# A change to a kernel

A Trainium2 kernel in raw Bass. Each change is traced through the code before it is run; then its result is given, and at the end why.

## The inputs

From the reference program:

~~~python
D_MODEL = 1024
BATCH = 1
SEQ = 256
DEPTH = 1
DEC_BATCH = 1
DEC_SEQ = 1024
PAST_LEN = 512
GRID_W = 64
HEAD_DIM = 64
ATTN_SCALE = HEAD_DIM ** -0.5
EPS = 1e-6
NA_HEADS = 8
NA_WIDTH = NA_HEADS * HEAD_DIM
NA_KH = 8
NA_KW = 16
NA_QCB = 16
NA_KCB = 32
NA_NCB = GRID_W // NA_QCB
WA_Q_HEADS = 8
WA_KV_HEADS = 2
WA_GROUP = WA_Q_HEADS // WA_KV_HEADS
WA_WIDTH = WA_Q_HEADS * HEAD_DIM
WA_KV_WIDTH = WA_KV_HEADS * HEAD_DIM
WINDOW = 128
WA_BLOCK = 128
ROPE_HALF = HEAD_DIM // 2
ROPE_BASE = 10000.0
IN_SPLITS = (NA_WIDTH, NA_WIDTH, NA_WIDTH, NA_WIDTH,
             WA_WIDTH, WA_KV_WIDTH, WA_KV_WIDTH, WA_WIDTH,
             D_MODEL, D_MODEL)
D_IN = 4 * NA_WIDTH + 2 * WA_WIDTH + 2 * WA_KV_WIDTH + 2 * D_MODEL
kernel_name = "hybrid_natten_swa_diffusion_step"
_drawn_inputs = setup_inputs
def setup_inputs(seed: int = 0) -> dict:
    key = jax.random.key(seed)
    ks = jax.random.split(key, 20)
    f32 = jnp.float32
    nrm = lambda k, shp, s: jax.random.normal(k, shp, f32) * s
    return {
        "x_prompt": nrm(ks[0], (BATCH, SEQ, D_MODEL), 1.0),
        "x_sample": nrm(ks[1], (DEC_BATCH, DEC_SEQ, D_MODEL), 1.0),
        "cache_a_k": nrm(ks[2], (DEC_BATCH, DEPTH, PAST_LEN, NA_HEADS, HEAD_DIM), 1.0),
        "cache_a_v": nrm(ks[3], (DEC_BATCH, DEPTH, PAST_LEN, NA_HEADS, HEAD_DIM), 1.0),
        "cache_b_k": nrm(ks[4], (DEC_BATCH, DEPTH, PAST_LEN, WA_KV_HEADS, HEAD_DIM), 1.0),
        "cache_b_v": nrm(ks[5], (DEC_BATCH, DEPTH, PAST_LEN, WA_KV_HEADS, HEAD_DIM), 1.0),
        "c": nrm(ks[6], (DEC_BATCH, D_MODEL), 1.0),
        "c_ctx": nrm(ks[7], (D_MODEL,), 1.0),
        "w_ada": nrm(ks[8], (DEPTH, D_MODEL, 3 * D_MODEL), D_MODEL ** -0.5),
        "b_ada": nrm(ks[9], (DEPTH, 3 * D_MODEL), 0.02),
        "w_in": nrm(ks[10], (DEPTH, D_MODEL, D_IN), D_MODEL ** -0.5),
        "rpb_a": nrm(ks[11], (DEPTH, NA_HEADS, 2 * NA_KH - 1, 2 * NA_KW - 1), 0.1),
        "sink_b": nrm(ks[12], (DEPTH, WA_Q_HEADS), 0.5),
        "w_br_a": nrm(ks[13], (DEPTH, NA_WIDTH, D_MODEL), NA_WIDTH ** -0.5),
        "w_br_b": nrm(ks[14], (DEPTH, WA_WIDTH, D_MODEL), WA_WIDTH ** -0.5),
        "w_out": nrm(ks[15], (DEPTH, D_MODEL, D_MODEL), D_MODEL ** -0.5),
        "final_norm_g": 1.0 + nrm(ks[16], (D_MODEL,), 0.02),
    }
def setup_inputs(seed=0):
    import zlib
    import numpy as np
    out = dict(_drawn_inputs(seed))
    spreads = {}
    factors = {'cache_a_k': 3.364,
     'cache_a_v': 3.015,
     'cache_b_k': 3.808,
     'cache_b_v': 3.406,
     'rpb_a': 64.0,
     'sink_b': 28.856,
     'final_norm_g': 8.197}
    for name, (base, spread) in spreads.items():
        noise = np.random.default_rng([zlib.crc32(name.encode()), seed]).standard_normal(out[name].shape)
        drawn = base * np.exp(spread * noise) if base else spread * noise
        out[name] = __import__('jax').numpy.asarray(drawn.astype(out[name].dtype))
    for name, factor in factors.items():
        out[name] = (out[name] * factor).astype(out[name].dtype)
    return out
~~~

## The kernel

This version passes the check below. Parts that the changes do not touch are left out, as marked.

~~~python
from contextlib import ExitStack
import numpy as np
import concourse.bass as bass
from concourse import mybir
F32 = mybir.dt.float32
F32R = mybir.dt.float32r
ALU = mybir.AluOpType
ACT = mybir.ActivationFunctionType
AX = mybir.AxisListType
P = 128
D = 1024
KD = D // P
LAT, PROMPT = 1024, 256
TOK = LAT + PROMPT
PAST = 512
HD = 64
GRID_W = 64
ROWS = LAT // GRID_W
NA_HEADS, NA_KH, NA_KW = 8, 8, 16
CB = 8
CW = GRID_W // CB
HALF_ROWS = ROWS // 2
BLOCKS = LAT // P
EDGE = 2 * P
WINDOW = 128
NB = 3 * P
SW = PAST + NB
PAIRS = 4
# ... lines 29 to 36 left out
UNITS = [(0, 0, 512), (0, 512, 384), (0, 896, 384), (1, 0, 384), (1, 384, 384), (1, 768, 512),
         (2, 0, 384), (2, 384, 384), (2, 768, 256), (2, 1024, 256)]
NU = len(UNITS)
# ... lines 40 to 48 stand in the diff
            mm = eng.matmul(out, lhs(a, k), rhs(b, k), start=(k == 0 and i == 0), stop=(k == n_k - 1 and i == 2))
    return mm
def front(nc, io, block, left, right, right_later, ident, scol, hm, wv, wkb, wt, wraw, craw, w_in, w_hi, w_lo):
    def sem(name):
        return nc.alloc_semaphore(name=name)
    ccol, bcol, modf, ss, rms, rstd, epsc = left["ccol"], left["bcol"], left["modf"], left["ss"], left["rms"], left["rstd"], left["epsc"]
    x1, x2, h32, pick = left["x1"], left["x2"], left["h32"], left["pick"]
    wada, x0 = right["wada"], right["x0"]
# ... lines 57 to 68 left out
    HW = VH * HD // 2
# ... lines 70 to 77 left out
    SPLIT = [(0, k) for k in (1, 3, 5, 7)] + [(1, k) for k in (1, 3, 5, 6)]
    ENDS = [7, 6]
# ... lines 80 to 83 left out
        sem(n) for n in ("silu_done", "scl_done", "mod_hi", "mod_lo", "ada_used", "mod_mm", "mod_row", "mod_col", "mod_ready"))
    sq_done, rms_done, rstd_done, xn_done, xt_done = (
        sem(n) for n in ("sq_done", "rms_done", "rstd_done", "xn_done", "xt_done"))
    h_done, hi_done, lo_done, wv_hi, wv_lo, wk_hi, wk_lo = (
        sem(n) for n in ("h_done", "hi_done", "lo_done", "wv_hi", "wv_lo", "wk_hi", "wk_lo"))
    k_mm, k_raw, k_swp, k_cos, k_sin, k_rot, k_hi, k_lo, k_copy = (
        sem(n) for n in ("k_mm", "k_raw", "k_swp", "k_cos", "k_sin", "k_rot", "k_hi", "k_lo", "k_copy"))
# ... lines 91 to 101 left out
    def released(eng, n):
        half, k = n // KD, n % KD
        if (half, k) in SPLIT:
# ... lines 105 to 120 left out
    def _(sp):
# ... lines 122 to 214 left out
    def _(pool):
        pool.memset(scol[:, :, 2:4], 0.0).then_inc(const_set, 1)
        pool.memset(epsc[:, :], EPS).then_inc(const_set, 1)
        pool.memset(pick[:, :], 0.0).then_inc(const_set, 1)
        pool.wait_ge(const_set, 3)
        pool.memset(pick[:, 0:1], 1.0).then_inc(const_set, 1)
        pool.memset(pick[:, 3:4], 1.0).then_inc(const_set, 1)
    @block.tensor
    def _(pe):
        def modulation(half, k):
            n = (SHIFT, SCALE)[half] + k
            end = k == ENDS[half]
            if (half, k) in SPLIT:
                j = SPLIT.index((half, k))
                pe.wait_ge(mod_lo, j + 1)
                for c in range(2):
                    for part in range(2):
                        mm = pe.matmul(v_ps[0:4, 2 * half + c, :], scl[:, k, :], mod_part(j, part)[:, c * 512:(c + 1) * 512],
# ... lines 233 to 235 left out
            else:
                ring_wait(pe, n)
                for c in range(2):
                    mm = pe.matmul(v_ps[0:4, 2 * half + c, :], scol[:, k, :], ring(n)[:, c * 512:(c + 1) * 512],
# ... lines 240 to 242 left out
        def columns(half):
            if half == 1:
                pe.wait_ge(mod_ready, 2)
            for b in range(KD):
# ... lines 247 to 249 left out
                mm = pe.transpose(mod_ps[:, 4 * blk:4 * blk + 4], modrow[:, b // 4, (b % 4) * P:(b % 4 + 1) * P],
# ... lines 251 to 297 left out
        for half, k in MODS:
# ... lines 299 to 441 left out
    def _(dve):
# ... lines 443 to 452 left out
        def mod_low(j):
            half, k = SPLIT[j]
# ... lines 455 to 513 left out
        bias = bcol[:, :].rearrange("p (b o) -> p b o", o=1)
# ... lines 515 to 582 left out
def pairs(nc, io, block, hm, ident, wt, wraw, craw, w_in, w_hi, w_lo, tiles, own, counts, earlier_stage, branch, f=None):
    A = branch == "a"
    def sem(name):
        return nc.alloc_semaphore(name=f"{name}_{branch}")
    q1, q2, kk, kc, pr, pt, ost, otmp = (tiles[n] for n in ("q1", "q2", "kk", "kc", "pr", "pt", "ost", "otmp"))
    gst = craw[:, :].rearrange("p (u c) -> p u c", u=2)
    mn, nm, mx, den, rden = (tiles[n] for n in ("mn", "nm", "mx", "den", "rden"))
    sink, nsink, nsk, esk, den2 = (tiles[n] for n in ("sink", "nsink", "nsk", "esk", "den2"))
    s_ps, t_ps, o_ps, d_ps = (tiles[n] for n in ("s_ps", "t_ps", "o_ps", "d_ps"))
    CH = 2 if A else 1
    vw, vc, vp = (own[n] for n in ("vw", "vc", "vp"))
    if A:
        comb = own["comb"]
        kout = otmp[:, 0:PROMPT]
    else:
        band, raw, swp, rot, cos, sin = (own[n] for n in ("band", "raw", "swp", "rot", "cos", "sin"))
# ... lines 599 to 602 left out
    if A:
        SPLITS = [(3, 0, 1), (4, 0, 2), (2, 1, 4), (0, 1, 7), (1, 1, STEPS)]
        READY = [BEFORE - 1, BEFORE, BEFORE - 2, BEFORE + 1, BEFORE + 2]
    else:
        SPLITS = [(2, 0, 1), (0, 1, 2), (3, 0, 4), (1, 1, STEPS)]
        READY = [BEFORE - 2, BEFORE, BEFORE + 1, BEFORE + 3]
    LAST_AT = 6
    NG = PROJ * 3
    if A:
        PROJECTED = [(0, 0, 0), (0, 1, 1), (0, 2, 2), (1, 2, 3), (1, 0, 1), (1, 1, 3)]
    else:
        PROJECTED = [(0, 2, 0), (0, 0, 1), (0, 1, 3)]
# ... lines 615 to 618 left out
    def tile(i, part, k):
        return wt[:, SLOT[i], part, k * P:(k + 1) * P]
    def ready(p, i):
        return p * TILES + READY[i]
    (craw_in, c_split, ckh, cvh, s_done, m_done, exp_done, r_done, p_done, t_done, hi_done, lo_done, pva_done,
     pvb_done, ot_done, o_done, d_done, g_done) = (counts[n] for n in COUNTS)
    g_out = [counts["g_out0"], counts["g_out1"]]
# ... lines 626 to 633 stand in the diff
            sem(n) for n in ("const_in", "band_in", "kk_in", "m3_done", "esk_done", "den_done"))
        r_raw, r_swp, r_cos, r_sin, r_rot, nsk_done = (
            sem(n) for n in ("r_raw", "r_swp", "r_cos", "r_sin", "r_rot", "nsk_done"))
        o_out_a, ko_out_a = earlier_stage
    sink_in = counts["sink_in"]
# ... lines 639 to 686 stand in the diff
        for p in range(PAIRS):
            body(p, not A and p == PAIRS - 1)
    def fresh(p):
        return A or p % 2 == 0
    def loads(p):
        return p if A else PAIRS + p // 2
    @block.sync
    def _(sp):
        if A:
            sp.dma_start(sink[:, :], io["sink"].to_broadcast([P, 8])).then_inc(sink_in, 16)
        else:
            sp.wait_ge(m_done, 2 * STEPS * PAIRS)
            sp.dma_start(cos[:, :], io["cos"]).then_inc(const_in, 16)
            sp.dma_start(sin[:, :], io["sin"]).then_inc(const_in, 16)
        def body(p, last):
            pb = p + base
            def load_tile(n):
                i, ahead, _ = SPLITS[n]
# ... lines 705 to 707 left out
                elif i >= PROJ:
                    src = io["w_gate"][(q + base) * GPP + (i - PROJ)]
                elif i == 1:
                    src = io["w_ka"][q]
                else:
                    src = io["w_q"][q + base]
                sp.wait_ge(w_lo, p * TILES + BEFORE + n)
                sp.dma_start(wraw[:, :], src).then_inc(w_in, 16)
            def load_caches():
                for slot in range(2):
# ... lines 718 to 726 stand in the diff
                for h in range(2):
                    for part in range(2):
                        r0 = HD * ((h + part) % 2)
                        sp.dma_start(kk[r0:r0 + HD, h, :].bitcast(F32), io["kb_d"][kv, part]).then_inc(kk_in, 16)
            if fresh(p):
                load_caches()
            load_tile(0)
# ... lines 734 to 741 stand in the diff
                for j in range(CB):
                    sp.dma_start(vw[:, j, :].bitcast(F32), v[j, :, :, p * 256:(p + 1) * 256]).then_inc(vw_in, 16)
                sp.dma_start(vp[:, :, :].bitcast(F32),
                             io["v_d"][LAT:TOK, bass.ds(p * 256, 256)].rearrange("(t p) n -> p t n", p=P)
                             ).then_inc(vw_in, 16)
            elif fresh(p):
                v = io["v_d"][:, kv * 128 + 1024:(kv + 1) * 128 + 1024]
                sp.dma_start(vw[:, :, :].bitcast(F32), v[0:LAT, :].rearrange("(t p) n -> p t n", p=P)).then_inc(vw_in, 16)
                sp.dma_start(vp[:, :, :].bitcast(F32), v[LAT:TOK, :].rearrange("(t p) n -> p t n", p=P)).then_inc(vw_in, 16)
            load_tile(1)
            if last:
                sp.wait_ge(x_used, p * NG + NG)
                sp.wait_ge(o_out_a, PAIRS * 16)
# ... lines 755 to 757 left out
            load_tile(2)
            load_tile(3)
# ... lines 760 to 775 stand in the diff
            pb = p + base
            pe.wait_ge(exp_done, pb * 2 * STEPS)
            def project(n):
# ... lines 779 to 785 left out
                mm = split_mm(pe, s_ps[:, bank, 0:tn], lambda a, k: tile(i, a, k),
                              lambda b, k: hm[:, b, k, t0:t0 + tn], KD)
                mm.then_inc(proj_done, 1)
            def unit(u):
# ... lines 790 to 793 left out
                if A and u == 0:
                    pe.wait_ge(v_lo, 2 * TOK // P)
# ... lines 796 to 815 stand in the diff
                else:
                    if s == 1:
                        pe.wait_ge(x_used, p * NG + (NG if A else 2))
                        pe.wait_ge(c_split, loads(p) * 3 + 2)
                    if s == 1 and not A:
                        pe.wait_ge(r_raw, p * NG + NG)
# ... lines 822 to 838 stand in the diff
                    pe.wait_ge(lo_done, chunk_base(p) + n - 1)
                for b, (kb, t) in enumerate(chunk_blocks(s)[c]):
                    mm = pe.transpose(t_ps[:, n % 2, b * P:(b + 1) * P], probs_block(s, t, kb), ident[:, :])
                mm.then_inc(t_done, 1)
# ... lines 843 to 850 stand in the diff
                    pe.wait_ge(c_split, loads(p) * 3 + 3)
                if s == 0 and A:
# ... lines 853 to 867 stand in the diff
                                       start=(half == 0 and part == 0 and (n == 0 or (s == 0 and c0 > 0 and n == 2))),
                                       stop=(part == 1 and ((half == 1 and n == len(work) - 1)
                                                            or (s == 0 and n % 2 == 1))),
                                       skip_group_check=True)
                mm.then_inc(pvb_done if half else pva_done, 1)
# ... lines 873 to 876 left out
            for s in range(STEPS + 1):
                if 0 < s < STEPS:
                    scores(s)
                if 3 <= s < STEPS:
                    weighted(s - 2, 1)
# ... lines 882 to 895 stand in the diff
        turns(pe, body)
    @block.scalar
    def _(act):
        if A:
            for done, count in stored:
                act.wait_ge(done, count)
        else:
            act.dma_start(band[:, :], io["band"]).then_inc(band_in, 16)
        def body(p, last):
            pb = p + base
            def split_keys():
                act.wait_ge(craw_in, (loads(p) + 1) * 32)
                for h in range(2):
                    r0 = HD * h
                    act.activation(kc[r0:r0 + HD, h, :], craw[r0:r0 + HD, 0:PAST], ACT.Copy,
# ... lines 911 to 915 left out
            def projected(n):
                _, g, bank = PROJECTED[n]
# ... lines 918 to 920 left out
                if A and n < 3:
                    sign = -1.0 if g == 2 else 1.0
                    act.activation(by_column(q1[0:HD, 0, :], g), rows(bank[0:HD, :], g), ACT.Copy, scale=sign).then_inc(xa, 1)
                    act.wait_ge(xd, p * 9 + 2 * n + 1)
                    act.activation(by_column(q1[0:HD, 1, :], g), rows(bank[HD:P, :], g), ACT.Copy, scale=sign).then_inc(xa, 1)
                elif A:
                    act.activation(by_column(kk[0:HD, 0, :], g), rows(bank[0:HD, :], g), ACT.Copy).then_inc(xa, 1)
                else:
# ... lines 929 to 939 left out
                    for h in range(2):
                        act.activation(q1[0:HD, h, tok], rot[h * HD:(h + 1) * HD, 0:tn], ACT.Copy
# ... lines 942 to 948 stand in the diff
                        act.wait_ge(pva_done, pb * STEPS + s)
                    if c == 2:
                        act.wait_ge(pvb_done, pb * SAMPLES + s - 1)
                    act.activation(pt[:, 0, c * 512:c * 512 + cols], t_ps[:, n % 2, 0:cols], ACT.Copy
                                   ).then_inc(hi_done, 1)
            def exps(s):
                for t in range(2):
# ... lines 956 to 966 stand in the diff
                                ex.then_inc(exp_done, 1)
                            if not A:
                                es = act.activation(esk[:, c:c + 1], nsk[:, h:h + 1], ACT.Exp, bias=mx[:, c:c + 1],
# ... lines 970 to 972 left out
                        continue
                    act.activation(probs_run(s, t), scores_run(s, t), ACT.Exp, bias=mx[:, t:t + 1], scale=-1.0,
                                   accum_out=den[:, t:t + 1]).then_inc(exp_done, 1)
                    if not A:
                        act.activation(esk[:, t:t + 1], nsk[:, t:t + 1], ACT.Exp, bias=mx[:, t:t + 1], scale=-1.0
# ... lines 978 to 989 left out
            def tile_high(n):
                i = SPLITS[n][0] if not (last and n == 3) else 2
                act.wait_ge(w_in, (p * TILES + BEFORE + n + 1) * 16)
                if A:
                    sem, value = [(proj_done, p * NG + 3), (proj_done, p * NG + 6), (d_done, pb * NU + ENDS[0]),
                                  (d_done, pb * NU + ENDS[1]), (d_done, pb * NU + ENDS[2])][n]
                else:
                    sem, value = [(d_done, pb * NU), (proj_done, p * NG + 3), (d_done, pb * NU + ENDS[0]),
# ... lines 998 to 1005 left out
            def low_half(s):
                if s == 0:
                    act.wait_ge(pva_done, pb * STEPS + 1)
                else:
                    act.wait_ge(pvb_done, pb * SAMPLES + s)
                act.wait_ge(o_done, pb * STEPS + s)
                cols = 4 * P if s == 0 else 2 * P
                if A and s == 0:
                    act.wait_ge(ko_out, (p + 1) * 16)
                act.activation(otmp[0:HD, 0:cols], o_ps[HD:P, 0:cols], ACT.Copy).then_inc(ot_done, 1)
# ... lines 1016 to 1025 left out
            if A:
                act.wait_ge(ko_done, p + 1)
                act.dma_start(io["new_ak"][p], kout[:, :]).then_inc(ko_out, 16)
            for s in range(STEPS + 1):
                if s == STEPS:
                    gate(s)
# ... lines 1032 to 1038 stand in the diff
                    gate(s)
# ... lines 1040 to 1046 stand in the diff
                if last and s == 5:
                    act.wait_ge(o_done, pb * STEPS + 3)
                    act.dma_start(io["o_d"][pb, :, 0:2 * P], ost[:, 0:2 * P]).then_inc(o_out, 16)
# ... lines 1050 to 1056 left out
            if not A:
                act.wait_ge(o_done, pb * STEPS + STEPS - 1)
                t0 = 2 * P if last else 0
                act.dma_start(io["o_d"][pb, :, t0:LAT - P], ost[:, t0:LAT - P]).then_inc(o_out, 16)
# ... lines 1061 to 1065 left out
            act.wait_ge(o_done, (pb + 1) * STEPS)
            t0 = 0 if A else LAT - P
            act.dma_start(io["o_d"][pb, :, t0:TOK], ost[:, t0:TOK]).then_inc(o_out, 16)
        turns(act, body)
    @block.vector
    def _(dve):
# ... lines 1072 to 1078 left out
        def body(p, last):
# ... lines 1080 to 1082 left out
            def split_keys():
                for h in range(2):
                    r0, r1 = HD * h, HD * (1 - h)
# ... lines 1086 to 1094 left out
            def projected(n):
                _, g, bank = PROJECTED[n]
# ... lines 1097 to 1123 left out
                elif A:
# ... lines 1125 to 1127 left out
                    if g == 2:
                        dve.wait_ge(ko_out, p * 16)
                        dve.tensor_scalar(kout[:, :], bank, 1.0 / KEY_SCALE, None, ALU.mult).then_inc(ko_done, 1)
# ... lines 1131 to 1135 left out
                else:
                    dve.wait_ge(r_raw, p * 3 + n + 1)
                    if g < 2:
# ... lines 1139 to 1146 left out
                        dve.tensor_tensor(rot[:, :], rot[:, :], swp[:, :], ALU.add).then_inc(r_rot, 1)
                        dve.wait_ge(r_rot, p * 2 + g + 1)
                    for h in range(2):
                        dve.tensor_copy(q1[HD:P, h, tok], rot[h * HD:(h + 1) * HD, 0:tn]).then_inc(xd, 1)
                    dve.wait_ge(xa, p * 6 + 2 * n + 2)
                    dve.wait_ge(xd, p * 6 + 2 * n + 2)
                    for h in range(2):
                        r = slice(h * HD, (h + 1) * HD)
                        last = dve.tensor_tensor(q2[r, h, tok], rot[r, 0:tn], q1[r, h, tok].bitcast(F32), ALU.subtract)
# ... lines 1156 to 1162 stand in the diff
                                      pt[:, 0, c * 512:c * 512 + cols].bitcast(F32), ALU.subtract).then_inc(lo_done, 1)
            def minima(s):
                dve.wait_ge(s_done, pb * STEPS + s + 1)
# ... lines 1166 to 1173 stand in the diff
                    dve.wait_ge(band_in, 16)
                    dve.wait_ge(m1_done, p * STEPS + s + 1)
                    dve.tensor_tensor(nm[:, 0:2], mn[:, 0:2], nsk[:, :], ALU.min).then_inc(m3_done, 1)
# ... lines 1177 to 1189 stand in the diff
            def prompt_minima():
# ... lines 1191 to 1205 stand in the diff
                if s > 0:
                    dve.wait_ge(p_done, pb * 2 * STEPS + 2 * s)
                n = 4 if s == 0 else 2
                if A:
                    dve.reciprocal(rden[:, 0:n], den[:, 0:n]).then_inc(r_done, 1)
                else:
                    dve.wait_ge(esk_done, p * 2 * STEPS + 2 * s + 2)
                    dve.tensor_tensor(den2[:, 0:n], den[:, 0:n], esk[:, 0:n], ALU.add).then_inc(den_done, 1)
                    dve.wait_ge(den_done, p * STEPS + s + 1)
                    dve.reciprocal(rden[:, 0:n], den2[:, 0:n]).then_inc(r_done, 1)
                dve.wait_ge(r_done, pb * STEPS + s + 1)
# ... lines 1217 to 1223 stand in the diff
                        continue
                    dve.tensor_scalar(probs_run(s, t), probs_run(s, t), rden[:, t:t + 1], None, ALU.mult
                                      ).then_inc(p_done, 1)
# ... lines 1227 to 1236 left out
            def tile_lows(s):
                for n, (_, _, at) in enumerate(SPLITS):
                    if (LAST_AT if last and n == 3 else at) == s:
                        tile_low(n)
            def add_halves(s):
                dve.wait_ge(ot_done, pb * STEPS + s + 1)
                if s == 0:
                    if not A:
                        dve.wait_ge(o_out_a, PAIRS * 16)
                    dve.wait_ge(o_out, p * (O_STORES * 16))
                if s == 0:
                    for h in range(2):
# ... lines 1249 to 1264 stand in the diff
                    split_keys()
                if n == 1 and A:
# ... lines 1267 to 1274 left out
            for s in range(STEPS + 1):
                if 0 < s < STEPS:
                    minima(s)
# ... lines 1278 to 1290 stand in the diff
                    first_gated(dve, f, s - 3)
            if last:
# ... lines 1293 to 1299 left out
    return o_out, (ko_out if A else x_used)
CT = 256
PIECES = 4
GSLOTS = 4
CHUNKS_ = TOK // CT
WT = 2 * KD
def weight(f, m, part):
    return f["wb"][m][:, part, :] if m < KD else f["wo"][m - KD][:, part, :]
# ... lines 1308 to 1320 left out
    for which, d in enumerate(("gates_d", "o_d")):
# ... lines 1322 to 1335 left out
def finish_tables(nc, own):
    def sem(name):
        return nc.alloc_semaphore(name=f"{name}_f")
# ... lines 1339 to 1344 left out
def finish(nc, io, block, f, counts, w_lo, o_out_a, ko_out, o_out, x_used):
    def sem(name):
        return nc.alloc_semaphore(name=f"{name}_f")
# ... lines 1348 to 1353 left out
    s_done, m_done, exp_done, c_split, lo_done, o_done, g_done, pvb_done = (
# ... lines 1355 to 1363 left out
        sem(n) for n in ("y_mm", "gated", "res", "sq", "rms", "r", "y"))
    ALL = 2 * PAIRS
# ... lines 1366 to 1373 left out
    def _(sp):
# ... lines 1375 to 1411 left out
        def body(i, first, last):
# ... lines 1413 to 1439 left out
            for e in range(2):
                dst = io["y"][bass.ds(i * CT + e * P, P), :]
# ... lines 1442 to 1448 left out
    def _(act):
        def silu(i, n):
            act.wait_ge(oz_in[n % 2], ((i - 1) * (PIECES // 2) + n // 2 + 2) * 32)
            act.activation(oz[:, n % 2, 1, :, :], oz[:, n % 2, 1, :, :], ACT.Silu).then_inc(silu_done, 1)
        def sigmoid(i, j):
            g = gt[(j + 2) % GSLOTS]
            act.wait_ge(gt_in[j % GSLOTS], (i * (KD // GSLOTS) + j // GSLOTS + 1) * 16)
            act.activation(g[:, :, :], g[:, :, :], ACT.Sigmoid).then_inc(sig_done, 1)
        def root(i, e):
            act.wait_ge(res, i * 4 + 2 * e + 2)
            act.activation(x[:, e, :], y[:, e, :], ACT.Square, accum_out=ss[:, e:e + 1]).then_inc(sq_done, 1)
            act.wait_ge(sq_done, i * 2 + e + 1)
            act.activation(rms[:, e:e + 1], ss[:, e:e + 1], ACT.Sqrt, bias=epsc[:, 0:1], scale=1.0 / D
                           ).then_inc(rms_done, 1)
        act.wait_ge(eps_set, 1)
        def body(i, first, last):
            sigmoid(i, 0)
            sigmoid(i, 1)
            if not first:
                for e in range(2):
                    root(i - 1, e)
            for j in range(KD):
                if 0 < j < KD - 1:
                    sigmoid(i, j + 1)
                if first:
                    for m in EXTRA[j]:
                        tile_high_f(act, f, m)
                act.wait_ge(summed, i * KD + j + 1)
                act.activation(mg[:, 0, j, :], tp[:, j % 2, 0, :], ACT.Copy).then_inc(mg_hi, 1)
            if not last:
                for n in range(PIECES):
                    silu(i + 1, n)
            if last:
                for e in range(2):
                    root(i, e)
        turns(act, body)
    @block.gpsimd
    def _(pool):
        def og_low(i, n):
            pool.wait_ge(og_hi, i * PIECES + n + 1)
            pool.tensor_tensor(og[:, n, 1, :, :], oz[:, n % 2, 0, :, :], og[:, n, 0, :, :].bitcast(F32), ALU.subtract
                               ).then_inc(og_lo, 1)
        pool.memset(epsc[:, 0:1], EPS).then_inc(eps_set, 1)
        def body(i, first, last):
            for j in range(KD):
                pool.wait_ge(b_prod, (i * KD + j) * 2 + 2)
                pool.tensor_tensor(tp[:, j % 2, 0, :], tp[:, j % 2, 0, :], tp[:, j % 2, 1, :], ALU.add
                                   ).then_inc(summed, 1)
                pool.wait_ge(mg_hi, i * KD + j + 1)
                pool.tensor_tensor(mg[:, 1, j, :], tp[:, j % 2, 0, :], mg[:, 0, j, :].bitcast(F32), ALU.subtract
                                   ).then_inc(mg_lo, 1)
            if not last:
                for n in range(PIECES):
                    og_low(i + 1, n)
        turns(pool, body)
    @block.tensor
    def _(pe):
        pe.wait_ge(exp_done, ALL * 2 * STEPS)
        def body(i, first, last):
            def branch(j, br):
# ... lines 1509 to 1519 left out
            for j0 in range(0, KD, 2):
                if first and j0 == 0:
                    for br in range(2):
                        branch(0, br)
                        branch(1, br)
                    continue
                for j in range(j0, j0 + 2):
# ... lines 1527 to 1533 stand in the diff
                for q, (a, b) in enumerate(((0, 0), (0, 1), (1, 0))):
                    mm = pe.matmul(y_ps[:, e, n * 512:(n + 1) * 512], mg[:, a, k, e * P:(e + 1) * P],
                                   wo[k][:, b, n * 512:(n + 1) * 512],
                                   start=(k == 0 and q == 0), stop=(k == KD - 1 and q == 2))
                if k == KD - 1:
                    mm.then_inc(y_mm, 1)
            for e in range(2):
                if first:
# ... lines 1542 to 1546 left out
                    continue
# ... lines 1548 to 1555 left out
    def _(dve):
# ... lines 1557 to 1571 left out
        def body(i, first, last):
# ... lines 1573 to 1592 left out
            for e in range(2):
# ... lines 1594 to 1596 left out
                for n in range(2):
                    half = slice(n * 512, (n + 1) * 512)
# ... lines 1599 to 1609 left out
def build(nc, io):
    w_in, w_hi, w_lo = (nc.alloc_semaphore(name=n) for n in ("w_in", "w_hi", "w_lo"))
# ... lines 1612 to 1629 left out
                right = dict(wada=sb(begin, "wada", [P, 6, D], side="right"), x0=sb(begin, "x0", [P, 4, D], side="right"))
# ... lines 1631 to 1679 left out
        own_f.update(wb=wb, wo=wo, stage=[x[:, 0, :], x[:, 1, :], wraw[:, :], craw[:, :]])
        own_f.update({n: tiles["norm_f"][:, 2 * i:2 * i + 2] for i, n in enumerate(("ss", "rms", "rstd", "epsc"))})
    counts = {n: nc.alloc_semaphore(name=n + "_pairs") for n in COUNTS + ("g_out0", "g_out1", "sink_in")}
    f = finish_tables(nc, own_f)
    with nc.Block() as block:
        stored, v_lo = front(nc, io, block, left, right, later, ident, small["scol"], hm, wv, wkb, wt, wraw, craw,
                             w_in, w_hi, w_lo)
        o_out_a, ko_out = pairs(nc, io, block, hm, ident, wt, wraw, craw, w_in, w_hi, w_lo, tiles, own_a, counts,
# ... lines 1688 to 1691 left out
def constants():
# ... lines 1693 to 1695 left out
    half = HD // 2
# ... lines 1697 to 1704 left out
def neighbourhood():
    r, q = np.arange(P)[:, None] // CW, np.arange(P)[:, None] % CW
    kr, kc = np.arange(P)[None] // CW, np.arange(P)[None] % CW
# ... lines 1708 to 1717 left out
def layout(x_prompt, x_sample, cache_a_k, cache_a_v, cache_b_k, cache_b_v, c, c_ctx, w_ada, b_ada, w_in, rpb_a,
# ... lines 1719 to 1730 left out
    cols = f(w_in)[0].reshape(KD, P, -1).transpose(1, 0, 2)
# ... lines 1732 to 1737 left out
    kb = f(cache_b_k)[0, 0].transpose(1, 2, 0)
# ... lines 1739 to 1755 left out
    io = {}
# ... lines 1757 to 1759 left out
        io[name] = nc.dram_tensor(name, shape, F32, kind="Internal").ap()
    for name, shape in OUTS.items():
        io[name] = nc.dram_tensor(name, shape, F32, kind="ExternalOutput").ap()
# ... lines 1763 to 1769 left out
~~~

## The check

Each version is built for the chip and then run in the instruction-level simulator with its race detector on. The run must end, and the outputs must be finite and agree with the reference within bounds. A version can fail by a data race, a semaphore race, a deadlock, NaN or inf, wrong values, a read of memory that it has not written, or a refusal by the build. The simulator fills memory that was never written with NaN and refuses most reads of bytes that still belong to an earlier tile.

## Change 1, to the kernel above

~~~diff
--- before.py
+++ after.py
@@ -40,9 +40,9 @@
 ENDS = [3, 6, 10]
 STEPS = 9
 SAMPLES = STEPS - 1
-CHUNKS = {"a": [2] + [4] * SAMPLES, "b": [2, 3] + [4] * (SAMPLES - 2) + [3]}
-NCHUNK = {b: sum(n) for b, n in CHUNKS.items()}
-CHUNKS_ALL = PAIRS * (NCHUNK["a"] + NCHUNK["b"])
+CHUNKS = [2, 3] + [4] * (SAMPLES - 2) + [3]
+CHUNK0 = [sum(CHUNKS[:s]) for s in range(STEPS)]
+NCHUNK = sum(CHUNKS)
 def split_mm(eng, out, lhs, rhs, n_k):
     for k in range(n_k):
         for i, (a, b) in enumerate(((0, 0), (0, 1), (1, 0))):
@@ -626,8 +626,7 @@
     proj_done, xa, xd, x_used = sem("proj_done"), sem("xa"), sem("xd"), sem("x_used")
     vw_in, m1_done, o_out = sem("vw_in"), sem("m1_done"), sem("o_out")
     if A:
-        comb_in = [sem("comb_in0"), sem("comb_in1")]
-        ko_done, ko_out, q2_zero = (sem(n) for n in ("ko_done", "ko_out", "q2_zero"))
+        comb_in, ko_done, ko_out = (sem(n) for n in ("comb_in", "ko_done", "ko_out"))
         stored, v_lo = earlier_stage
     else:
         const_in, band_in, kk_in, m3_done, esk_done, den_done = (
@@ -639,48 +638,41 @@
     base = 0 if A else PAIRS
     def grid(ap, r0, nr, c0, ncol):
         return ap[..., 0:LAT].rearrange("p (r c) -> p r c", c=GRID_W)[:, r0:r0 + nr, c0:c0 + ncol]
-    chunks = CHUNKS[branch]
-    chunk0 = [sum(chunks[:s]) for s in range(STEPS)]
     def chunk_base(p):
-        return (0 if A else PAIRS * NCHUNK["a"]) + p * NCHUNK[branch]
+        return (p + base) * NCHUNK
     def rows(ap, g):
         return ap.rearrange("p (r j c) -> p r j c", r=HALF_ROWS, c=CW) if A and g < 2 else ap
     def by_column(ap, g):
         if g == 2 or not A:
             return ap[..., GROUPS[g][0]:GROUPS[g][0] + GROUPS[g][1]]
         return ap[..., 0:LAT].rearrange("p (j r c) -> p r j c", r=ROWS, c=CW)[:, g * HALF_ROWS:(g + 1) * HALF_ROWS]
-    def tile_of(s, t):
-        return 2 * ((s - 1) % 4) + t if A else s - 1
-    def near0(s, t):
-        return max(tile_of(s, t) - 1, 0)
-    def near_n(s, t):
-        return min(tile_of(s, t) + 2, BLOCKS) - near0(s, t)
+    def near0(s):
+        return max(s - 2, 0)
+    def near_n(s):
+        return min(s + 1, BLOCKS) - near0(s)
     def near_bank(s, t):
-        w = near_n(s, t) * P
+        w = near_n(s) * P
         return s_ps[:, 2 * t, PAST - w:PAST] if s % 2 else s_ps[:, 2 * t + 1, 0:w]
     def scores_run(s, t):
-        w = near_n(s, t) * P
+        w = near_n(s) * P
         both = s_ps[:, 2 * t:2 * t + 2, :].rearrange("p a b -> p (a b)")
         return both[:, PAST - w:] if s % 2 else both[:, 0:PAST + w]
     def probs_run(s, t):
-        w = near_n(s, t) * P
+        w = near_n(s) * P
         return pr[:, t, NB - w:SW] if s % 2 else pr[:, t, NB:NB + PAST + w]
     def prompt_scores(t, h):
-        return s_ps[:, 2 * t, h * PROMPT:(h + 1) * PROMPT]
+        return s_ps[:, 2 * h, t * PROMPT:(t + 1) * PROMPT]
     def prompt_probs(t, h):
         return pr[:, t, NB + h * PROMPT:NB + (h + 1) * PROMPT]
     def probs_block(s, t, kb):
-        c0 = NB + kb * P if kb < 4 or s % 2 == 0 else NB + (kb - 4 - near_n(s, t)) * P
+        c0 = NB + kb * P if kb < 4 or s % 2 == 0 else NB + (kb - 4 - near_n(s)) * P
         return pr[:, t, c0:c0 + P]
-    def shared(s):
-        ends = [(near0(s, t), near0(s, t) + near_n(s, t)) for t in range(2)]
-        return [(b, [t for t in range(2) if ends[t][0] <= b < ends[t][1]]) for b in range(ends[0][0], ends[1][1])]
     def chunk_blocks(s):
         if s == 0 and A:
             return [[(2 * h + kb, t) for kb in range(2) for t in range(2)] for h in range(2)]
         if s == 0:
             return [[(2 * h + kb, t) for h in range(2) for t in range(2)] for kb in range(2)]
-        near = [(4 + b - near0(s, t), t) for b, ts in shared(s) for t in ts]
+        near = [(4 + b, t) for b in range(near_n(s)) for t in (0, 1)]
         ctx_ = [(kb, t) for kb in range(4) for t in (0, 1)]
         return [c for c in (ctx_[0:4], ctx_[4:8], near[0:4], near[4:6]) if c]
     def turns(eng, body):
@@ -718,9 +710,9 @@
                     sp.wait_ge(g_out[slot], pb * (NU // 2) * 16)
                 sp.dma_start(craw[:, 0:PAST], io["ck" + branch][p]).then_inc(craw_in, 16)
                 sp.dma_start(craw[:, PAST:PAST + 4 * CH * HD], io["cv" + branch][p]).then_inc(craw_in, 16)
-            def load_bias(h):
+            def load_bias():
                 sp.wait_ge(m_done, pb * 2 * STEPS)
-                sp.dma_start(comb[:, h, :], io["bias"][2 * p + h]).then_inc(comb_in[h], 16)
+                sp.dma_start(comb[:, :, :], io["bias"][2 * p:2 * p + 2].rearrange("h p c -> p h c")).then_inc(comb_in, 16)
             kv = 0 if A else p // 2
             if not A and fresh(p):
                 sp.wait_ge(s_done, pb * STEPS)
@@ -734,8 +726,7 @@
             if A:
                 for done, count in stored:
                     sp.wait_ge(done, count)
-                load_bias(0)
-                load_bias(1)
+                load_bias()
             sp.wait_ge(pvb_done, pb * SAMPLES)
             if A:
                 v = io["v_d"][0:LAT, :].rearrange("(r j c) n -> j r c n", r=ROWS, j=CB)
@@ -760,16 +751,6 @@
             if A:
                 load_tile(4)
         turns(sp, body)
-    @block.gpsimd
-    def _(pool):
-        if not A:
-            return
-        for done, count in stored:
-            pool.wait_ge(done, count)
-        for h in range(2):
-            r1 = HD * (1 - h)
-            pool.memset(q2[r1:r1 + HD, h, :].bitcast(F32), 0.0).then_inc(q2_zero, 1)
-            pool.wait_ge(q2_zero, h + 1)
     @block.tensor
     def _(pe):
         def body(p, last):
@@ -796,20 +777,14 @@
                 pe.wait_ge(g_done, pb * NU + u)
                 mm = split_mm(pe, d_ps[:, 0:n], lambda a, k: tile(i, a, k), lambda b, k: hm[:, b, k, t0:t0 + n], KD)
                 mm.then_inc(d_done, 1)
-            def score(s, t, out, rhs, head=None):
-                if s == 0:
-                    h, q0 = head, LAT + t * P
-                elif A:
-                    h, q0 = (s - 1) // 4, tile_of(s, t) * P
-                else:
-                    h, q0 = t, tile_of(s, t) * P
-                cols = lambda ap: ap[..., q0:q0 + P]
-                pe.matmul(out, cols(q1[:, h, :]), rhs(h, slice(0, P)), start=True, stop=False)
-                return pe.matmul(out, cols(q2[:, h, :]), rhs(h, slice(0, P)), start=False, stop=True)
+            def score(s, t, out, k, part, head=None):
+                h, q0 = (head, LAT + t * P) if s == 0 else (t, (s - 1) * P)
+                if part == 0:
+                    return pe.matmul(out, q1[:, h, q0:q0 + P], k[:, h], start=True, stop=False)
+                r = slice(h * HD, (h + 1) * HD)
+                return pe.matmul(out, q2[r, h, q0:q0 + P], k[r, h], start=False, stop=True)
             def scores(s):
                 if s == 0:
-                    if A:
-                        pe.wait_ge(q2_zero, 2)
                     pe.wait_ge(x_used, p * NG + PROMPT_READY)
                     if not A:
                         pe.wait_ge(kk_in, (p // 2 + 1) * 64)
@@ -822,17 +797,21 @@
                     if s == 5 and not A:
                         pe.wait_ge(x_used, p * NG + NG)
                     pe.wait_ge(exp_done, pb * 2 * STEPS + 2 * s)
-                for t in range(2):
-                    if s == 0:
-                        for head in range(2):
-                            mm = score(s, t, prompt_scores(t, head), lambda h, r: kk[r, h, LAT:TOK], head)
-                        continue
-                    score(s, t, s_ps[:, 2 * t + s % 2, :], lambda h, r: kc[r, h, :])
-                    near = slice(near0(s, t) * P, (near0(s, t) + near_n(s, t)) * P)
-                    mm = score(s, t, near_bank(s, t), lambda h, r: kk[r, h, near])
+                near = slice(near0(s) * P, (near0(s) + near_n(s)) * P) if s > 0 else slice(LAT, TOK)
+                if s == 0:
+                    for part in range(2):
+                        for t in range(2):
+                            for head in range(2):
+                                mm = score(s, t, prompt_scores(t, head), kk[:, :, near], part, head)
+                else:
+                    for part in range(2):
+                        for t in range(2):
+                            score(s, t, s_ps[:, 2 * t + s % 2, :], kc[:, :, :], part)
+                        for t in range(2):
+                            mm = score(s, t, near_bank(s, t), kk[:, :, near], part)
                 mm.then_inc(s_done, 1)
             def transposes(s, c):
-                n = chunk0[s] + c
+                n = CHUNK0[s] + c
                 if c == 0:
                     pe.wait_ge(p_done, pb * 2 * STEPS + 2 * s + 2)
                 if n >= 2:
@@ -843,8 +822,8 @@
             def weighted(s, half):
                 if s == 0:
                     pe.wait_ge(vw_in, (p + 1) * 16 * (CB + 1) if A else (p // 2 + 1) * 32)
-                last_chunk = chunks[s] if half else 2
-                pe.wait_ge(lo_done, chunk_base(p) + chunk0[s] + last_chunk)
+                last_chunk = CHUNKS[s] if half else 2
+                pe.wait_ge(lo_done, chunk_base(p) + CHUNK0[s] + last_chunk)
                 if half == 0:
                     pe.wait_ge(o_done, pb * STEPS + s)
                 if half == 0 and s == 1:
@@ -853,15 +832,14 @@
                     work = [(vp[:, kb, h * P:(h + 1) * P], 4 * h + 2 * kb, 2 * h, 2) for h in range(2) for kb in range(2)]
                 elif s == 0:
                     work = [(vp[:, kb, 0:P], 4 * kb, 0, 4) for kb in range(2)]
-                elif half == 0:
-                    h = (s - 1) // 4 if A else 0
-                    work = [(vc[:, kb, h, :], 2 * kb, 0, 2) for kb in range(4)]
+                elif A:
+                    near = [vw[:, near0(s) + b, :] for b in range(near_n(s))]
+                    both = near if half else [vc[:, kb, :, :].rearrange("p h c -> p (h c)") for kb in range(4)]
+                    work = [(v[:, t * P:(t + 1) * P], 8 * half + 2 * b + t, t, 1) for b, v in enumerate(both) for t in range(2)]
                 else:
-                    h = (s - 1) // 4 if A else 0
-                    work, b0 = [], 8
-                    for b, ts in shared(s):
-                        work.append((vw[:, b, h * P:(h + 1) * P], b0, ts[0], len(ts)))
-                        b0 += len(ts)
+                    near = [vw[:, near0(s) + b, :] for b in range(near_n(s))]
+                    both = near if half else [vc[:, kb, 0, :] for kb in range(4)]
+                    work = [(v, 8 * half + 2 * b, 0, 2) for b, v in enumerate(both)]
                 for n, (v, b0, c0, nb) in enumerate(work):
                     for part in range(2):
                         mm = pe.matmul(o_ps[:, c0 * P:(c0 + nb) * P], v, pt[:, part, b0 * P:(b0 + nb) * P],
@@ -882,14 +860,14 @@
                 if s == STEPS:
                     unit(s)
                 if s > 0:
-                    for c in range(min(2, chunks[s - 1])):
+                    for c in range(min(2, CHUNKS[s - 1])):
                         transposes(s - 1, c)
                 if s < STEPS:
                     unit(s)
                 else:
                     weighted(s - 2, 1)
                 if s > 0:
-                    for c in range(2, chunks[s - 1]):
+                    for c in range(2, CHUNKS[s - 1]):
                         transposes(s - 1, c)
                     weighted(s - 1, 0)
             weighted(STEPS - 1, 1)
@@ -942,7 +920,7 @@
                                        ).then_inc(xa, 1)
             def high(s, chunks):
                 for c in chunks:
-                    n = chunk0[s] + c
+                    n = CHUNK0[s] + c
                     cols = len(chunk_blocks(s)[c]) * P
                     act.wait_ge(t_done, chunk_base(p) + n + 1)
                     if c == 0:
@@ -956,11 +934,11 @@
                     n = pb * 2 * STEPS + 2 * s + t + 1
                     act.wait_ge(m_done, n)
                     if t == 0:
-                        act.wait_ge(t_done, chunk_base(p) + (chunk0[s - 1] + min(2, chunks[s - 1]) if s > 0 else 0))
+                        act.wait_ge(t_done, chunk_base(p) + (CHUNK0[s - 1] + min(2, CHUNKS[s - 1]) if s > 0 else 0))
                         act.wait_ge(r_done, pb * STEPS + s)
                     if s == 0:
                         for h in range(2):
-                            c = 2 * t + h
+                            c = 2 * h + t
                             ex = act.activation(prompt_probs(t, h), prompt_scores(t, h), ACT.Exp, bias=mx[:, c:c + 1],
                                                 scale=-1.0, accum_out=den[:, c:c + 1])
                             if h == 1:
@@ -1032,7 +1010,7 @@
                 elif s >= 2:
                     low_half(s - 2)
                 if s > 0:
-                    high(s - 1, range(min(2, chunks[s - 1])))
+                    high(s - 1, range(min(2, CHUNKS[s - 1])))
                 if 0 < s < STEPS:
                     exps(s)
                 if s < STEPS:
@@ -1040,7 +1018,7 @@
                 if s == STEPS:
                     low_half(s - 2)
                 if s > 0:
-                    high(s - 1, range(2, chunks[s - 1]))
+                    high(s - 1, range(2, CHUNKS[s - 1]))
                 gate_out(s)
                 if s < STEPS:
                     tile_highs(s)
@@ -1156,7 +1134,7 @@
                     last.then_inc(x_used, 1)
             def low(s, chunks):
                 for c in chunks:
-                    n = chunk0[s] + c
+                    n = CHUNK0[s] + c
                     cols = len(chunk_blocks(s)[c]) * P
                     dve.wait_ge(hi_done, chunk_base(p) + n + 1)
                     dve.tensor_tensor(pt[:, 1, c * 512:c * 512 + cols], t_ps[:, n % 2, 0:cols],
@@ -1166,8 +1144,7 @@
                 dve.tensor_reduce(mn[:, 0:2], s_ps[:, :, :].rearrange("p (t b) c -> p t b c", b=2)[:, :, s % 2, :],
                                   AX.X, ALU.min).then_inc(m1_done, 1)
                 if A:
-                    h = (s - 1) // 4
-                    dve.wait_ge(comb_in[h], (p + 1) * 16)
+                    dve.wait_ge(comb_in, (p + 1) * 16)
                     dve.wait_ge(m1_done, p * SAMPLES + s)
                     least = mn
                 else:
@@ -1177,13 +1154,12 @@
                     dve.wait_ge(m3_done, p * SAMPLES + s)
                     least = nm
                 for t in range(2):
-                    b = tile_of(s, t)
                     if A:
-                        c0 = 0 if 0 < b < BLOCKS - 1 else NB if b == 0 else NB + EDGE
-                        near = comb[:, h, c0:c0 + near_n(s, t) * P]
+                        c0 = 0 if 1 < s < SAMPLES else NB if s == 1 else NB + EDGE
+                        near = comb[:, t, c0:c0 + near_n(s) * P]
                     else:
-                        c0 = P if b == 0 else 0
-                        near = band[:, c0:c0 + near_n(s, t) * P]
+                        c0 = P if s == 1 else 0
+                        near = band[:, c0:c0 + near_n(s) * P]
                     bank = near_bank(s, t)
                     dve.tensor_tensor_reduce(bank, bank, near, -1.0 if A else 1.0, least[:, t:t + 1], ALU.add, ALU.min,
                                              mx[:, t:t + 1]).then_inc(m_done, 1)
@@ -1191,15 +1167,15 @@
                 dve.wait_ge(s_done, pb * STEPS + 1)
                 if not A:
                     dve.wait_ge(r_raw, p * 3 + 2)
-                both = s_ps[:, :, :].rearrange("p (t b) (h c) -> p t b h c", b=2, h=2)[:, :, 0, :, :]
-                grid4 = lambda ap: ap[:, :].rearrange("p (t h) -> p t h", h=2)
+                both = s_ps[:, :, :].rearrange("p (h b) (t c) -> p h b t c", b=2, t=2)[:, :, 0, :, :]
+                grid4 = lambda ap: ap[:, :].rearrange("p (h t) -> p h t", t=2)
                 if A:
                     dve.tensor_reduce(grid4(mx), both, AX.X, ALU.min).then_inc(m_done, 2)
                     return
                 dve.tensor_reduce(grid4(mn), both, AX.X, ALU.min).then_inc(m1_done, 1)
                 dve.wait_ge(m1_done, p * STEPS + 1)
                 dve.wait_ge(nsk_done, p + 2)
-                sk = nsk[:, :].rearrange("p (o h) -> p o h", o=1).to_broadcast([P, 2, 2])
+                sk = nsk[:, :].rearrange("p (h o) -> p h o", o=1).to_broadcast([P, 2, 2])
                 dve.tensor_tensor(grid4(mx), grid4(mn), sk, ALU.min).then_inc(m_done, 2)
             def normalise(s):
                 dve.wait_ge(exp_done, pb * 2 * STEPS + 2 * s + 2)
@@ -1217,7 +1193,7 @@
                 for t in range(2):
                     if s == 0:
                         for h in range(2):
-                            c = 2 * t + h
+                            c = 2 * h + t
                             scaled = dve.tensor_scalar(prompt_probs(t, h), prompt_probs(t, h), rden[:, c:c + 1], None,
                                                        ALU.mult)
                         scaled.then_inc(p_done, 1)
@@ -1249,16 +1225,14 @@
                         c = slice(2 * h * P, 2 * (h + 1) * P)
                         last = dve.tensor_tensor(ost[HD * h:HD * h + HD, LAT:TOK], o_ps[0:HD, c], otmp[0:HD, c], ALU.add)
                     last.then_inc(o_done, 1)
-                elif A:
-                    h, j = (s - 1) // 4, (s - 1) % 4
-                    dst = grid(ost[HD * h:HD * h + HD, :], 0, ROWS, 2 * CW * j, 2 * CW).rearrange("p r (t c) -> p t r c", t=2)
-                    dve.tensor_tensor(dst, o_ps[0:HD, 0:2 * P].rearrange("p (t r c) -> p t r c", t=2, c=CW),
-                                      otmp[0:HD, 0:2 * P].rearrange("p (t r c) -> p t r c", t=2, c=CW), ALU.add
-                                      ).then_inc(o_done, 1)
                 else:
                     for t in range(2):
-                        last = dve.tensor_tensor(ost[HD * t:HD * t + HD, (s - 1) * P:s * P],
-                                                 o_ps[0:HD, t * P:(t + 1) * P], otmp[0:HD, t * P:(t + 1) * P], ALU.add)
+                        o, o_low = o_ps[0:HD, t * P:(t + 1) * P], otmp[0:HD, t * P:(t + 1) * P]
+                        dst = ost[HD * t:HD * t + HD, (s - 1) * P:s * P]
+                        if A:
+                            o, o_low = (ap.rearrange("p (r c) -> p r c", c=CW) for ap in (o, o_low))
+                            dst = grid(ost[HD * t:HD * t + HD, :], 0, ROWS, CW * (s - 1), CW)
+                        last = dve.tensor_tensor(dst, o, o_low, ALU.add)
                     last.then_inc(o_done, 1)
             for n in range(NG):
                 if n == 1 and fresh(p):
@@ -1278,13 +1252,13 @@
                 if 2 <= s < STEPS:
                     add_halves(s - 2)
                 if s > 0:
-                    low(s - 1, range(min(2, chunks[s - 1])))
+                    low(s - 1, range(min(2, CHUNKS[s - 1])))
                 if s == STEPS:
                     add_halves(s - 2)
                 if 0 < s < STEPS:
                     normalise(s)
                 if s > 0:
-                    low(s - 1, range(2, chunks[s - 1]))
+                    low(s - 1, range(2, CHUNKS[s - 1]))
                 if s < STEPS:
                     tile_lows(s)
                 if last and 3 <= s < 6:
@@ -1527,7 +1501,7 @@
                     for br in range(2):
                         branch(j, br)
             if first:
-                pe.wait_ge(lo_done, CHUNKS_ALL)
+                pe.wait_ge(lo_done, ALL * NCHUNK)
                 pe.wait_ge(o_done, ALL * STEPS)
                 pe.wait_ge(g_done, ALL * NU)
             def output(e, n, k):
~~~

### Trace

1. Hunks in order.
 - Constants: `CHUNKS` becomes one list for both branches, with `CHUNK0` and `NCHUNK`.
 - Semaphores: `comb_in` becomes single; `q2_zero` goes.
 - Helpers: `near0`, `near_n`, `near_bank` and `probs_block` lose the tile; `prompt_scores` moves to bank 2*h, column half t.
 - SP: one `load_bias` DMA fills `comb`.
 - Pool: the block that zeroed half of `q2` is removed.
 - PE: `score` takes `part`; `q2` and keys are read on 64 rows for part 1; `scores` loops part outermost; `weighted` gets a new A work list.
 - ACT: chunk names; `den`/`mx` column 2*h+t.
 - DVE: `comb`/`band` offsets, prompt layout, `add_halves` for A.
 - Finish: the `lo_done` total is `ALL * NCHUNK`.

2. Do chunk counts agree with chunk lists in A? `near_n(1)` = min(2,8)-0 = 2, so 4 near blocks and 2+1 = 3 chunks. `near_n(4)` = 5-2 = 3, so 6 blocks and 4 chunks. `near_n(8)` = 8-6 = 2, so 3 chunks. `CHUNKS = [2, 3] + [4] * 6 + [3]` gives the same, and s=0 gives 2. The sum is 32. `chunk_base(p)` = (p+base)*32, so B starts at 128, just where A ends. The finish wait is 8*32 = 256. No wait is starved.

3. `comb_in`: one DMA per pair adds 16, and DVE waits `(p + 1) * 16`. Only one increment is in flight per pair, because the load waits `m_done >= pb*2*STEPS`, which needs every minima of the previous pair. The source view `h p c -> p h c` matches `comb[:, :, :]`. Offsets: s=1 uses NB with width 256 = EDGE, s=8 uses NB+EDGE with width 256, and the middle uses 0 with width 384. These regions are the ones the earlier code read for first, last and inner blocks.

4. Removing the Pool memset: is an unwritten half of `q2` now read? The only printed read is `q2[r, h, q0:q0 + P]` with `r = slice(h*HD, (h+1)*HD)`, and B's printed write is `q2[r, h, tok]` with that same `r`. A's write lies in omitted lines, but the removed memset zeroed only `r1 = HD*(1-h)`, which shows the data half is `r`. The one wait on `q2_zero` went with it. The key rows agree: B loads `kk` part 0 into `HD*h`, the high part, so the term is low query times high key.

5. Part 1 now uses a 64-row operand, at row 0 for head 0 and row 64 for head 1. Can two row tiles write one bank at once? The Trainium skill's PSUM page states that writes from different row tiles of one tiling mode into one bank × quadrant collide. For s>0 head t writes only banks 2t and 2t+1: at s=1 the context is in banks 1 and 3, and near columns are in banks 0 and 2. For s=0 head h is confined to bank 2h. The heads never share a bank, so this hazard is avoided by layout.

6. Accumulation for s>0. Part 0 at s=1 issues start=True into bank 1 (t=0 context), bank 3, bank 0 (near) and bank 2. Each open group has a bank of its own. Part 1 then accumulates into the same four. For s=4 the context banks are 0 and 2, and the near banks are 1 and 3. Again one group per bank, so the sums are right.

7. Accumulation for s=0. The printed order is `for part in range(2): for t in range(2): for head in range(2)`, with `prompt_scores(t, h)` = `s_ps[:, 2 * h, t * PROMPT:(t + 1) * PROMPT]`, PROMPT = 256. By hand, part 0:
 - (t0,h0): start=True, bank 0, columns 0:256.
 - (t0,h1): start=True, bank 2, columns 0:256.
 - (t1,h0): start=True, bank 0, columns 256:512.
 - (t1,h1): start=True, bank 2, columns 256:512.
 Part 1, start=False: (t0,h0) into bank 0 columns 0:256, and so on.
 Does the third matmul disturb the first group? The PSUM page says a first matmul clears the written bits over the whole 2 KiB bank on the quadrants it writes, whatever columns it addresses. All 128 query rows, hence all four quadrants, are written. So after (t1,h0) the bits of bank 0 columns 0:256 are clear, with data intact.

8. Following that on: part 1 (t0,h0) meets clear bits, so it overwrites. Columns 0:256 then hold only low query × high key, a tiny residual; the `q1` product is gone. Bank 2 suffers the same for (t0,h1). The t=1 columns keep their bits and accumulate properly. Earlier each prompt group ran both parts before the next start, so a cleared bit did not matter. No line between the parts restores the bits.

9. Does the loss reach an output? `prompt_minima` and `exps(0)` read those columns, giving a near-uniform softmax over 256 keys in A for prompt rows t=0. `normalise`, `transposes(0, c)` and `weighted(0, 0)` carry it to `ost[..., LAT:TOK]`, stored in `o_d`, then y for prompt tokens. B has the same defect, tempered only by the sink. Everything stays finite: min, exp of non-positive differences, and den at least about 1 in A, and in B once `esk` is added. Reference scores come from real query-key products, so the difference is large.

10. Could a check on groups stop this first? `weighted` passes `skip_group_check=True` and `score` does not, so some check on groups exists. What it refuses is not printed, and nothing shows it fires on a second start in an open bank.

11. Remaining places. A's `weighted`: `work` alternates t, columns 0:128 and 128:256 of one bank, with start only at n=0 of half 0; t=1 finds clear bits and overwrites once, then both accumulate. `pt` block 8*half+2*b+t matches `chunk_blocks`, which lists (4+b, t) at position 2b+t after 8 context blocks. `add_halves` in A writes 64 × 16 × 8 from 128 columns, and head t goes to rows HD*t. `den`/`mx` at 2*h+t matches `(h t)` in `grid4`, with `sk` broadcast over t. All consistent.

12. Weighing: waits, counts, biases and row tiles hold. One certain fault remains, on every schedule since PE issues in order: the s=0 interleaving makes the first prompt tile lose its main product in both heads and branches. The forecast is finite wrong values, with a group-check refusal as the lesser possibility.

Verdict before the run: it gives wrong values (chance of passing: 5 in 100).

### Result

The version failed with a data race.

~~~text
RaceCondition: Single-core race (core 0)
WRITE(wada) without proper synchronization with prior op WRITE(norm_f) which is Pool instruction #10, but this WRITE is only synchronized with Pool instructions through #4. The current op is SDMA packets on HWDGE queue of SP (qSPDynamicHW) engines 0,1,2,3,4,5,6,7,8,9,10,11,12,13,14,15 (#8 on engine 0).
Prior Instruction I-13007 :  PL Memset out=[dt.float32@norm_f_set+6:[[8, 128], [1, 1]]] mode=Const constant=897988541  update:S[eps_set_f]++1
Current Instruction I-60 :  SP DMACopy out=[dt.float32@wada_set+5120:[[6144, 128], [1, 1024]]] in=[dt.float32@in_w_ada_set+1966080:[[3072, 128], [1, 1024]]] queue=qSPDynamicHW mode=Copy oob_is_err=True cce_op=AluOpType.bypass single_packet=False ant_dge_precooked=True  update:S[ring_in5]+=16
~~~

## Trying a fix

The prior write, I-13007, is the finish's `pool.memset(epsc[:, 0:1], EPS)`: `epsc` is a slice of `norm_f`, and the constant's bits are 1e-6. The current write, I-60, is SP's load into `wada`, a front-stage tile. The message shows that the two overlap and that this load is ordered after Pool only through #4, while the memset is #10. Nothing before the memset waits. The change deleted the Pool block of `pairs`, and with the zeroing of `q2` went `for done, count in stored: pool.wait_ge(done, count)`, the only printed wait that held Pool back until the front stage's stores. Pool then runs into the finish while `wada` is still filling. The waits must return without the memsets; `stored` is at hand in `pairs`, not in `finish`. Behind the race, the fault of steps 7 and 8 stands separately: each prompt group must close before the next start in its bank.

~~~diff
--- before.py
+++ after.py
@@ -752,4 +752,9 @@
                 load_tile(4)
         turns(sp, body)
+    @block.gpsimd
+    def _(pool):
+        if A:
+            for done, count in stored:
+                pool.wait_ge(done, count)
     @block.tensor
     def _(pe):
@@ -800,7 +805,7 @@
                 near = slice(near0(s) * P, (near0(s) + near_n(s)) * P) if s > 0 else slice(LAT, TOK)
                 if s == 0:
-                    for part in range(2):
-                        for t in range(2):
-                            for head in range(2):
+                    for t in range(2):
+                        for head in range(2):
+                            for part in range(2):
                                 mm = score(s, t, prompt_scores(t, head), kk[:, :, near], part, head)
                 else:
~~~

Pool again passes the waits on `stored` before the memset of `epsc`, as in the passing version, and adds no increment, so no count moves. With part innermost, the start of the second prompt tile clears only bits of a finished group; heads keep separate banks and the last matmul still raises `s_done`. The remaining risk is a left-out write of `q2` or `kk` in branch A that does not fit the 64-row reads, or another race so far hidden. Chance of passing: 82 in 100.

The patched version passed the check.

The run confirms the restored `stored` order against the race; the patched version was not run on a chip. The patch cures it. No run tested the prompt hunk alone, so it is not proven. What `stored` counts is left out, so that it covers the `wada` loads rests on the passing run. "Nothing before the memset waits" overlooks `pool.wait_ge(const_set, 3)`, Pool's own count. Neither "must" holds: a wait on `exp_done` in `finish`, or one start per bank, would also serve.

## Why change 1 failed

Engines run independently, and only semaphores order their accesses to shared bytes; the Trainium skill's architecture overview states this. Before the change, Pool's waits on `stored` in `pairs` stood ahead of its write in `finish`, and so protected bytes that `front` had used before.

A chip could give wrong values. An early memset can be overwritten by weights, so the square root gets a wrong bias, or it can damage a weight tile. That is not run.

The trace in hindsight. Step 4 went wrong. It asked only about unwritten `q2` rows and the key rows, and said "The one wait on `q2_zero` went with it". That count is false: the change removes two waits on `q2_zero`, `pe.wait_ge(q2_zero, 2)` and Pool's own `pool.wait_ge(q2_zero, h + 1)`. Step 4 never asked which later Pool instruction relied on the `stored` waits, and no step visited Pool in `finish`. Step 12's "waits, counts, biases and row tiles hold" is therefore false as to waits.

Steps 7 and 8 found a separate fault, and by the PSUM page that reasoning holds. No run of the failing version reached a value comparison, so the runs do not show it. The patched version closes each prompt group before the next start in its bank, and passed with both hunks together. The forecast ranked wrong values first, while the race stops the run earlier.

To carry over. When a change deletes an engine's block, list every wait in it, not just those on its own semaphore, and follow that engine's queue through its later reads and writes: check that each is still ordered against every conflicting access to the same bytes by another engine or a DMA.
